# A change to a kernel

A Trainium2 kernel in Tile for eight cores. Each change is traced through the code before it is run; then its result is given, and at the end why.

## The reference

~~~python
import math
import jax, jax.numpy as jnp
from jax import lax
import numpy as np
D_MODEL = 2048
BATCH = 1
SEQ = 512
DEPTH = 1
MIX_WIDTH = D_MODEL
ATTN_WIDTH = MIX_WIDTH // 2
CONV_WIDTH = MIX_WIDTH - ATTN_WIDTH
N_HEADS = 8
HEAD_DIM = ATTN_WIDTH // N_HEADS
QK_DIM = HEAD_DIM // 2
CONV_K = 3
D_FF = ((8 * D_MODEL + 3 * 256 - 1) // (3 * 256)) * 256
N_BUCKETS = 32
MAX_DISTANCE = 128
Q_BLOCK = 128
NORM_EPS = 1e-6
SUBLN_EPS = 1e-5
IN_COLS = 3 * ATTN_WIDTH + 3 * CONV_WIDTH
kernel_name = "hybrid_diffattn_shortconv_sandwich"
def rms_norm(x, g, eps=NORM_EPS):
    xf = x.astype(jnp.float32)
    y = xf * lax.rsqrt(jnp.mean(xf * xf, axis=-1, keepdims=True) + eps)
    return (y * g.astype(jnp.float32)).astype(x.dtype)
def rel_bucket(dist):
    n = jnp.maximum(dist, 0)
    max_exact = N_BUCKETS // 2
    nf = jnp.maximum(n, max_exact).astype(jnp.float32)
    large = max_exact + (jnp.log(nf / max_exact) / math.log(MAX_DISTANCE / max_exact)
                         * (N_BUCKETS - max_exact)).astype(jnp.int32)
    large = jnp.minimum(large, N_BUCKETS - 1)
    return jnp.where(n < max_exact, n, large)
def diff_attention(q, k, v, lam, rel_bias):
    b, s = q.shape[0], q.shape[1]
    nb = s // Q_BLOCK
    scale = QK_DIM ** -0.5
    k_pos = jnp.arange(s, dtype=jnp.int32)
    q_blocks = q.reshape(b, nb, Q_BLOCK, N_HEADS, 2, QK_DIM).transpose(1, 0, 2, 3, 4, 5)
    starts = jnp.arange(nb, dtype=jnp.int32) * Q_BLOCK
    def block(args):
        q_blk, start = args
        q_pos = start + jnp.arange(Q_BLOCK, dtype=jnp.int32)
        dist = q_pos[:, None] - k_pos[None, :]
        bias = jnp.transpose(rel_bias[rel_bucket(dist)], (2, 0, 1)).astype(jnp.float32)
        logits = jnp.einsum('bqhcd,bkhcd->bhcqk', q_blk, k).astype(jnp.float32) * scale
        logits = logits + bias[None, :, None]
        logits = jnp.where(dist >= 0, logits, -jnp.inf)
        p = jax.nn.softmax(logits, axis=-1)
        w = (p[:, :, 0] - lam * p[:, :, 1]).astype(v.dtype)
        return jnp.einsum('bhqk,bkhe->bqhe', w, v)
    o = lax.map(block, (q_blocks, starts))
    return o.transpose(1, 0, 2, 3, 4).reshape(b, s, N_HEADS, HEAD_DIM)
def short_conv(h, w):
    return lax.conv_general_dilated(
        h, w[:, None, :].astype(h.dtype), window_strides=(1,),
        padding=[(CONV_K - 1, 0)], dimension_numbers=('NWC', 'WIO', 'NWC'),
        feature_group_count=h.shape[-1])
def setup_float32(seed: int = 0) -> dict:
    key = jax.random.key(0)
    ks = jax.random.split(key, 20)
    f32 = jnp.float32
    nrm = lambda k, shape, s: jax.random.normal(k, shape, f32) * s
    gain = lambda k, shape: 1.0 + 0.05 * jax.random.normal(k, shape, f32)
    return {
        "x": jax.random.normal(ks[0], (BATCH, SEQ, D_MODEL), f32),
        "w_in": nrm(ks[1], (DEPTH, D_MODEL, IN_COLS), D_MODEL ** -0.5),
        "w_out": nrm(ks[2], (DEPTH, MIX_WIDTH, D_MODEL), MIX_WIDTH ** -0.5),
        "lambda_q1": nrm(ks[3], (DEPTH, QK_DIM), 0.1),
        "lambda_k1": nrm(ks[4], (DEPTH, QK_DIM), 0.1),
        "lambda_q2": nrm(ks[5], (DEPTH, QK_DIM), 0.1),
        "lambda_k2": nrm(ks[6], (DEPTH, QK_DIM), 0.1),
        "subln_gain": gain(ks[7], (DEPTH, HEAD_DIM)),
        "conv_w": nrm(ks[8], (DEPTH, CONV_K, CONV_WIDTH), CONV_K ** -0.5),
        "conv_norm_gain": gain(ks[9], (DEPTH, CONV_WIDTH)),
        "rel_bias": nrm(ks[10], (N_BUCKETS, N_HEADS), 0.5),
        "w_gate": nrm(ks[11], (DEPTH, D_MODEL, D_FF), D_MODEL ** -0.5),
        "w_up": nrm(ks[12], (DEPTH, D_MODEL, D_FF), D_MODEL ** -0.5),
        "w_down": nrm(ks[13], (DEPTH, D_FF, D_MODEL), D_FF ** -0.5),
        "norm_mix_pre": gain(ks[14], (DEPTH, D_MODEL)),
        "norm_mix_post": gain(ks[15], (DEPTH, D_MODEL)),
        "norm_ffn_pre": gain(ks[16], (DEPTH, D_MODEL)),
        "norm_ffn_post": gain(ks[17], (DEPTH, D_MODEL)),
    }
def reference_float32(x, w_in, w_out, lambda_q1, lambda_k1, lambda_q2, lambda_k2, subln_gain,
              conv_w, conv_norm_gain, rel_bias, w_gate, w_up, w_down,
              norm_mix_pre, norm_mix_post, norm_ffn_pre, norm_ffn_post):
    b, s, _ = x.shape
    A, C = ATTN_WIDTH, CONV_WIDTH
    split_at = [A, 2 * A, 3 * A, 3 * A + C, 3 * A + 2 * C]
    for l in range(DEPTH):
        lambda_init = 0.8 - 0.6 * math.exp(-0.3 * l)
        hn = rms_norm(x, norm_mix_pre[l])
        proj = hn @ w_in[l]
        q, k, v, gate_b, gate_c, hc = jnp.split(proj, split_at, axis=-1)
        q = q.reshape(b, s, N_HEADS, 2, QK_DIM)
        k = k.reshape(b, s, N_HEADS, 2, QK_DIM)
        v = v.reshape(b, s, N_HEADS, HEAD_DIM)
        lam = (jnp.exp(jnp.sum(lambda_q1[l].astype(jnp.float32) * lambda_k1[l].astype(jnp.float32)))
               - jnp.exp(jnp.sum(lambda_q2[l].astype(jnp.float32) * lambda_k2[l].astype(jnp.float32)))
               + lambda_init)
        a = diff_attention(q, k, v, lam, rel_bias)
        a = rms_norm(a, subln_gain[l], SUBLN_EPS) * (1.0 - lambda_init)
        a = a.reshape(b, s, A)
        c = gate_b * short_conv(gate_c * hc, conv_w[l])
        c = rms_norm(c, conv_norm_gain[l])
        mix = jnp.concatenate([a, c], axis=-1) @ w_out[l]
        x = x + rms_norm(mix, norm_mix_post[l])
        hn = rms_norm(x, norm_ffn_pre[l])
        f = (jax.nn.silu(hn @ w_gate[l]) * (hn @ w_up[l])) @ w_down[l]
        x = x + rms_norm(f, norm_ffn_post[l])
    return x
_drawn_inputs = setup_float32
def setup_float32(seed=0):
    import zlib
    import numpy as np
    out = dict(_drawn_inputs(seed))
    spreads = {}
    factors = {'lambda_q1': 3.938, 'lambda_k1': 2.858, 'lambda_q2': 8.0}
    for name, (base, spread) in spreads.items():
        noise = np.random.default_rng([zlib.crc32(name.encode()), seed]).standard_normal(out[name].shape)
        drawn = base * np.exp(spread * noise) if base else spread * noise
        out[name] = __import__('jax').numpy.asarray(drawn.astype(out[name].dtype))
    for name, factor in factors.items():
        out[name] = (out[name] * factor).astype(out[name].dtype)
    return out
def setup_inputs():
    return {k: jnp.asarray(v).astype(jnp.bfloat16) for k, v in setup_float32(0).items()}
def reference(**inputs):
    out = reference_float32(**{k: v.astype(jnp.float32) for k, v in inputs.items()})
    return jax.tree.map(lambda v: v.astype(jnp.bfloat16), out)
~~~

## The kernel

This version passes the check below. Parts that the changes do not touch are left out, as marked.

~~~python
import math
import numpy as np
import ml_dtypes
import concourse.bass as bass
from concourse import mybir
BF = mybir.dt.bfloat16
F32 = mybir.dt.float32
ALU = mybir.AluOpType
ACT = mybir.ActivationFunctionType
AX = mybir.AxisListType
SYNC = mybir.DependencyInfo(mybir.DependencyClass.Sync, mybir.DependencyReason.DATA)
GROUPS = [list(range(8))]
ALL = ("core_a", "core_b", "hbm")
D = 2048
S = 512
P = 128
KT = D // P
# ... lines 18 to 25 left out
        "conv_norm_gain": (None, ALL),
    }
def _bucket(n):
    n = max(n, 0)
    if n < 16:
        return n
    v = np.float32(np.log(np.float32(n) / np.float32(16.0))) / np.float32(math.log(8.0)) * np.float32(16.0)
    return min(16 + int(v), 31)
def kernel(tc, ins, outs):
    nc = tc.nc
    out = outs[0]
    ident_np = np.eye(P, dtype=np.float32)
    anti_np = ident_np[::-1].copy()
    sel_np = np.zeros((P, 2, 32), np.float32)
    for r in range(8):
# ... lines 41 to 47 stand in the diff
            if i % 16 == j % 16:
                bsel_np[i, j] = 1.0
    oh_np = np.zeros((33, 384), np.float32)
    for m in range(384):
        dist = 255 - m
        if dist >= 0:
# ... lines 54 to 78 stand in the diff
            if len(chain) >= depth:
                tc.add_manual_dep(d.ins, chain[-depth].ins.name, SYNC, reason="bound the loads in flight")
            chain.append(d)
        def gain(nm):
            g = cp.tile([P, 256], BF, name="g_" + nm)
# ... lines 84 to 108 stand in the diff
        nc.vector.memset(rb[:], NEG)
        nc.gpsimd.dma_start(out=rb[0:32, :], in_=ins["rel_bias"][:, bass.ds(gpid, 1)])
        lamt = cp.tile([P, 4, 64], BF, name="lamt")
        for i, nm in enumerate(("lambda_q1", "lambda_k1", "lambda_q2", "lambda_k2")):
            nc.gpsimd.dma_start(out=lamt[:, i, :], in_=ins[nm].broadcast_to([P, 64]))
        cw = cp.tile([P, 3], BF, name="cw")
        nc.gpsimd.dma_start(out=cw[:], in_=ins["conv_w"][0].rearrange("k c -> c k"))
        cg = cp.tile([P, 1], BF, name="cg")
# ... lines 117 to 125 stand in the diff
            nc.sync.dma_start(out=xt[:, t, :], in_=src.rearrange("a (q f) -> q a f", q=8))
        bsel = cp.tile([P, P], F32, name="bsel")
        nc.sync.dma_start(out=bsel[:], in_=bsel_d[:])
        wo = cp.tile([P, 2, D], BF, name="wo")
        for i in range(2):
            wload(wo[:, i, :], w_out[0, bass.ds(spid * 128 + 1024 * i, 128), :])
        g_mix_post = gain("norm_mix_post")
        g_ffn_pre = gain("norm_ffn_pre")
        g_ffn_post = gain("norm_ffn_post")
        wg = cp.tile([P, KT, FF], BF, name="wg")
        wu = cp.tile([P, KT, FF], BF, name="wu")
        for c0, c1 in ((0, 256), (256, 512), (512, 704)):
            for k0 in range(0, KT, 8):
# ... lines 139 to 144 stand in the diff
        eps6 = cp.tile([P, 1], F32, name="eps6")
# ... lines 146 to 153 stand in the diff
            r = wk.tile([P, w], F32, name=name + "rs", bufs=2)
            nc.scalar.activation(r[:], ln[:], ACT.Exp, scale=-0.5)
            return r
        def rstd_pow(ssq, n, eps, name="r"):
            ms = wk.tile([P, 1], F32, name=name + "ms", bufs=2)
            nc.vector.tensor_scalar(ms[:], ssq, 1.0 / n, eps, op0=ALU.mult, op1=ALU.add)
            r = wk.tile([P, 1], F32, name=name + "rs", bufs=2)
            nc.gpsimd.tensor_tensor(r[:], ms[:], nhalf[:], op=ALU.pow)
            return r
        def row_ssq(src, name):
            junk = wk.tile([P, 256], BF, name="junk", bufs=2)
            ss = wk.tile([P, 1], F32, name=name + "ss", bufs=2)
            nc.scalar.activation(junk[:], src, ACT.Square, accum_out=ss[:])
            pb = bank(name + "pb")
            nc.tensor.matmul(pb[:, 0:1], lhsT=bsel[:], rhs=ss[:], start=True, stop=True)
            return pb[:, 0:1]
        def send(cc, sem, dst, src, **pat):
# ... lines 171 to 186 stand in the diff
                for s in range(4):
                    q = 2 * s + h
                    nc.tensor.matmul(po[32 * s:32 * s + 32, 0:256], lhsT=sel[:, h * 32:(h + 1) * 32],
# ... lines 190 to 255 stand in the diff
        v = cp.tile([P, 4, P], BF, name="v")
        u = cp.tile([P, 2 + S], F32, name="u")
        nc.vector.memset(u[:, 0:2], 0.0)
        aT = cp.tile([P, 4, P], BF, name="aT")
        cT = cp.tile([P, 4, P], BF, name="cT")
        class Plan:
            def __init__(self):
                self.now, self.side, self.n = 0.0, [], 0
            def add(self, gen, delay=0.0):
                self.side.append([self.now + delay, self.n, gen])
                self.n += 1
            def step(self, e):
                before = self.now
                try:
                    d = next(e[2])
                    if callable(d):
                        e[0] = d
                    else:
                        e[0] = self.now + d
                except StopIteration:
                    self.side.remove(e)
            def ready(self, e):
                return e[0]() if callable(e[0]) else e[0] <= self.now
            def run_ready(self):
                while True:
# ... lines 281 to 284 left out
            def dense(self, fn, cost):
                self.run_ready()
                fn()
                self.now += cost
            def until(self, cond):
                self.run_ready()
                while not cond():
                    times = [e[0] for e in self.side if not callable(e[0])]
                    assert times, "nothing left to wait for"
                    self.now = max(self.now, min(times))
                    self.run_ready()
        plan = Plan()
        done = {}
        def has(*keys):
            return lambda: all(done.get(k, 1e9) <= plan.now for k in keys)
        def mark(key, delay=0.0):
            done[key] = plan.now + delay
        def wake(delay):
            def g():
                yield delay
            plan.add(g())
        COL = 1 / 1950.0
# ... lines 307 to 325 stand in the diff
                for i in range(nt):
                    nc.tensor.transpose(pt[:, i * P:(i + 1) * P], vT[:, i * P:(i + 1) * P], ident)
# ... lines 328 to 356 stand in the diff
                yield 1.3
                pss = bank("pss")
                nc.tensor.matmul(pss[0:1, 0:n], lhsT=ones[:, 0:1], rhs=c2[:, 0:n], start=True, stop=True)
                css = wk.tile([1, 256], F32, name="css", bufs=2)
                nc.scalar.copy(css[:, 0:n], pss[0:1, 0:n])
# ... lines 362 to 368 stand in the diff
                yield 2.0
            plan.add(task())
        def attention(t):
            yield has(("qkv", t // 2))
            nk = (t + 1) * P
            qs = slice(t * P, (t + 1) * P)
            lo = max(t - 1, 0) * P
            bw = nk - lo
            s_ = [bank("s0"), bank("s1")]
            for c in range(2):
                cs = slice(64 * c, 64 * c + 64)
                nc.tensor.matmul(s_[c][:, 0:nk], lhsT=qT[cs, qs], rhs=kT[cs, 0:nk], start=True, stop=False, skip_group_check=True)
            for c in range(2):
                nc.tensor.matmul(s_[c][:, lo:nk], lhsT=anti, rhs=hank[:, 256 - bw:256], start=False, stop=True, skip_group_check=True)
            nm = wk.tile([P, 2], F32, name="nm", bufs=3)
            sm = wk.tile([P, 2], F32, name="sm", bufs=3)
            pe = wk.tile([P, 2, 512], BF, name="pe", bufs=2)
            for c in range(2):
                nc.vector.tensor_reduce(nm[:, c:c + 1], s_[c][:, 0:nk], axis=AX.X, op=ALU.max, negate=True)
                nc.scalar.activation(pe[:, c, 0:nk], s_[c][:, 0:nk], ACT.Exp, bias=nm[:, c:c + 1], accum_out=sm[:, c:c + 1])
            r = wk.tile([P, 2], F32, name="rcp", bufs=3)
            nc.vector.reciprocal(r[:], sm[:])
            f1 = wk.tile([P, 1], F32, name="f1", bufs=3)
            nc.vector.scalar_tensor_tensor(f1[:], nlam[:], sm[:, 0:1], r[:, 1:2], op0=ALU.mult, op1=ALU.mult)
            dg = wk.tile([P, P], BF, name="dg", bufs=2)
            nc.vector.tensor_scalar(dg[:], ident, f1[:, 0:1], None, op0=ALU.mult)
            yield 2.6 + 2.2 * nk / 1000
            pw = bank("pw")
            for kt in range(t + 1):
                ks = slice(kt * P, (kt + 1) * P)
                nc.tensor.matmul(pw[:, ks], lhsT=pe[:, 0, ks], rhs=ident, start=True, stop=False)
                nc.tensor.matmul(pw[:, ks], lhsT=pe[:, 1, ks], rhs=dg[:], start=False, stop=True)
            wT = wk.tile([P, 512], BF, name="wT", bufs=2)
            nc.scalar.copy(wT[:, 0:nk], pw[:, 0:nk])
            yield 0.6 + nk / 1200
            po = bank("po")
            for kt in range(t + 1):
                nc.tensor.matmul(po[:, 0:P], lhsT=wT[:, kt * P:(kt + 1) * P], rhs=v[:, kt, :], start=(kt == 0), stop=(kt == t))
            o = wk.tile([P, P], F32, name="o", bufs=2)
            nc.vector.tensor_scalar(o[:], po[:, 0:P], r[:, 0:1], None, op0=ALU.mult)
            junk = wk.tile([P, P], BF, name="junka", bufs=2)
            ss = wk.tile([P, 1], F32, name="ass", bufs=3)
            nc.scalar.activation(junk[:], o[:], ACT.Square, accum_out=ss[:])
            rr = rstd_act(ss[:], P, eps5, name="a")
            ob = wk.tile([P, P], BF, name="ob", bufs=2)
            nc.vector.tensor_scalar(ob[:], o[:], rr[:, 0:1], None, op0=ALU.mult)
            yield 2.6
            pt = bank("apt", BF)
            nc.tensor.transpose(pt[:, 0:P], ob[:], ident)
            nc.scalar.activation(aT[:, t, :], pt[:, 0:P], ACT.Copy, scale=sg8[:, 0:1])
            mark(("a", t), 0.6)
            yield 0.6
        x1 = cp.tile([P, 4, 256], F32, name="x1")
        def row_post(po, g, base, dst, name):
            junk = wk.tile([P, 256], BF, name="junk", bufs=2)
            ss = wk.tile([P, 1], F32, name=name + "ss", bufs=2)
            nc.scalar.activation(junk[:], po, ACT.Square, accum_out=ss[:])
            yield 0.8
            pb = bank(name + "pb")
            nc.tensor.matmul(pb[:, 0:1], lhsT=bsel[:], rhs=ss[:], start=True, stop=True)
            r = rstd_pow(pb[:, 0:1], D, 1e-6, name=name)
            tmp = wk.tile([P, 256], F32, name="tmp", bufs=2)
            nc.vector.scalar_tensor_tensor(tmp[:], po, r[:, 0:1], g[:], op0=ALU.mult, op1=ALU.mult)
            nc.vector.tensor_tensor(dst, tmp[:], base, op=ALU.add)
# ... lines 433 to 440 stand in the diff
                eng(mp[:, n * 512:(n + 1) * 512], pm[n][:])
            plan.now += 8 * 512 * COL
            send(c1, sem_m[t], rs[:, t, :], mp[:], rearrange="R (S a) f -> S (R a) f")
            yield 4.2
            po = sum_rows(rs[:, t, :], "m")
            plan.now += 0.3
            yield 0.0
            yield from row_post(po[:, 0:256], g_mix_post, xt[:, t, :], x1[:, t, :], "nm_")
            junk = wk.tile([P, 256], BF, name="junk", bufs=2)
            ss = wk.tile([P, 1], F32, name="n2ss", bufs=2)
            nc.scalar.activation(junk[:], x1[:, t, :], ACT.Square, accum_out=ss[:])
            yield 3.2
            pb = bank("n2pb")
            nc.tensor.matmul(pb[:, 0:1], lhsT=bsel[:], rhs=ss[:], start=True, stop=True)
            r = rstd_pow(pb[:, 0:1], D, 1e-6, name="n2_")
            hn = wk.tile([P, 256], BF, name="hn", bufs=2)
            nc.vector.scalar_tensor_tensor(hn[:], x1[:, t, :], r[:, 0:1], g_ffn_pre[:], op0=ALU.mult, op1=ALU.mult)
            yield 2.2
            pt = bank("n2pt", BF)
            for b in range(2):
                nc.tensor.transpose(pt[:, b * P:(b + 1) * P], hn[:, b * P:(b + 1) * P], ident)
            hT = wk.tile([P, 256], BF, name="hT", bufs=4)
            nc.vector.tensor_copy(hT[:], pt[:, 0:256])
            send(c1, sem_h[t], h2[:, t], hT[:], repeat="R p f -> S p R f")
            mark(("h2", t), 3.2)
            yield 3.2
        hf = cp.tile([P, 6, S], BF, name="hf")
        def ffn_up(t0, nt):
            n = nt * P
            sl = slice(t0 * P, t0 * P + n)
            def unit(m, p_, w_sb, kts):
                ms = slice(m * P, (m + 1) * P)
# ... lines 473 to 486 stand in the diff
                    nc.tensor.matmul(pu[64:128, 0:n], lhsT=wu[:, kt, 640:704], rhs=mov(h2, t0, nt, kt), start=(kt == 0), stop=(kt == KT - 1), tile_position=(0, 64), skip_group_check=True)
            plan.dense(lambda: unit2(range(KT)), 16 * n * COL)
            sv = wk.tile([P, 256], BF, name="sv", bufs=3)
            nc.scalar.activation(sv[64:128, 0:n], pg[0:64, 0:n], ACT.Silu)
            nc.vector.tensor_tensor(hf[0:64, 5, sl], pu[64:128, 0:n], sv[64:128, 0:n], op=ALU.mult)
            nc.vector.tensor_tensor(hf[64:128, 5, sl], pu[64:128, 0:n], sv[64:128, 0:n], op=ALU.mult)
# ... lines 493 to 499 stand in the diff
            def half(n):
                for m in (n, n + 2):
                    hs = slice(0, 64) if m < 2 else slice(64, 128)
                    nc.tensor.matmul(pd[m][:], lhsT=hf[hs, 5, ts_], rhs=wdl[hs, n * 512:(n + 1) * 512], start=False, stop=True, skip_group_check=True)
            for n in (0, 2, 1, 3):
                plan.dense(lambda: full(n), 5 * 512 * COL)
                if n >= 2:
                    plan.dense(lambda: half(n - 2), 512 * COL)
                    for m, eng in ((n - 2, nc.scalar.copy), (n, nc.vector.tensor_copy)):
                        eng(fp[:, m * 512:(m + 1) * 512], pd[m][:])
            send(c2, sem_f[t], rs2[:, t, :], fp[:], rearrange="R (S a) f -> S (R a) f")
            plan.add(down_post(t))
        def down_post(t):
            yield 4.2
            po = sum_rows(rs2[:, t, :], "f")
            plan.now += 0.3
            ob = wk.tile([P, 256], BF, name="outb", bufs=2)
            yield from row_post(po[:, 0:256], g_ffn_post, x1[:, t, :], ob[:], "nf_")
# ... lines 518 to 530 stand in the diff
        cc1.__exit__(None, None, None)
        wda = cp.tile([P, 5 * D + 1024], BF, name="wda", tag="big")
        wd = wda[:, 0:5 * D].rearrange("p (k f) -> p k f", k=5)
        wdl = wda[:, 5 * D:]
        wload(wdl[0:64, :], ins["w_down"][0, 640:704, 0:1024])
        wload(wdl[64:128, :], ins["w_down"][0, 640:704, 1024:2048])
        for k in range(5):
            wload(wd[:, k, :], ins["w_down"][0, k * P:(k + 1) * P, :])
        rs2 = rs
        ev = cp.tile([P, 4, D], BF, name="ev", tag="hx")
        cc2 = tc.collective(replica_groups=GROUPS, shared_outs=[rs2[:], ev[:]], sems=8)
        c2 = cc2.__enter__()
        sem_f, sem_o = c2.sems[0:4], c2.sems[4:8]
        down(0)
# ... lines 545 to 548 left out
        plan.until(lambda: not plan.side)
        cc2.__exit__(None, None, None)
~~~

## The check

Each version is built for the chip and then run in the instruction-level simulator with its race detector on. The run must end, and the outputs must be finite and agree with the reference within bounds. A version can fail by a data race, a semaphore race, a deadlock, NaN or inf, wrong values, a read of memory that it has not written, or a refusal by the build. The simulator fills memory that was never written with NaN and refuses most reads of bytes that still belong to an earlier tile. Tile gives a tile its slot at its first write; tiles of one tag take their slots in the order in which the code first writes them, while other ready work may be reordered; a deadlock over slots is found when the kernel is built.

## Change 1, to the kernel above

~~~diff
--- before.py
+++ after.py
@@ -41,7 +41,7 @@
         for a in range(16):
             for h in range(2):
                 sel_np[r * 16 + a, h, h * 16 + a] = 1.0
-    cb_np = np.concatenate([ident_np, anti_np, sel_np.reshape(P, 64), np.ones((P, P), np.float32)], axis=1)
+    cb_np = np.concatenate([anti_np, sel_np.reshape(P, 64), np.ones((P, P), np.float32)], axis=1)
     bsel_np = np.zeros((P, P), np.float32)
     for i in range(P):
         for j in range(P):
@@ -54,25 +54,21 @@
             oh_np[_bucket(dist), m] = 1.0
         else:
             oh_np[32, m] = 1.0
-    bsel2_np = np.zeros((P, P), np.float32)
-    for i in range(P):
-        bsel2_np[i, i // 8 * 8:i // 8 * 8 + 8] = 1.0
-    bsel2_d = nc.inline_tensor(bsel2_np, name="bsel2")
+    id_d = nc.inline_tensor(ident_np.astype(ml_dtypes.bfloat16), name="idf")
     cb_d = nc.inline_tensor(cb_np.astype(ml_dtypes.bfloat16), name="cbf")
     bsel_d = nc.inline_tensor(bsel_np, name="bsel")
     oh_d = nc.inline_tensor(oh_np.astype(ml_dtypes.bfloat16), name="onehot")
     bias_d = nc.dram_tensor("bias_scratch", [1, 384], BF)
     x, w_in, w_out = ins["x"], ins["w_in"], ins["w_out"]
-    spid = nc.sync.partition_id()
-    apid = nc.scalar.partition_id()
-    gpid = nc.gpsimd.partition_id()
     import contextlib
     with contextlib.ExitStack() as st:
         cp = st.enter_context(tc.sbuf_pool(name="cp", bufs=1))
         wk = st.enter_context(tc.sbuf_pool(name="wk", bufs=2))
-        ps = st.enter_context(tc.psum_pool(name="ps", bufs=8))
+        ps = st.enter_context(tc.psum_pool(name="ps", bufs=4))
         def bank(name, dtype=F32):
-            return ps.tile([P, 512 if dtype == F32 else 1024], dtype, name=name, tag="ps")
+            return ps.tile([P, 512 if dtype == F32 else 1024], dtype, name=name, tag="ps", bufs=4)
+        def acc(name):
+            return ps.tile([P, 512], F32, name=name, tag="acc", bufs=4)
         chain = []
         def wload(dst, src, depth=3):
             d = nc.sync.dma_start(out=dst, in_=src)
@@ -84,25 +80,34 @@
             src = ins[nm][0, :].rearrange("(q o f) -> q o f", q=8, o=1)
             nc.sync.dma_start(out=g[:], in_=src.broadcast_to([8, 16, 256]))
             return g
-        x0 = cp.tile([P, 4, 256], BF, name="x0")
-        for eng, pid, t0 in ((nc.sync, spid, 0), (nc.scalar, apid, 2)):
-            src = x[0].rearrange("(t r a) (q f) -> r (a q) t f", t=4, r=8, q=8)[bass.ds(pid, 1)][0]
-            eng.dma_start(out=x0[:, t0:t0 + 2, :], in_=src[:, t0:t0 + 2, :])
-        bsel2 = cp.tile([P, P], F32, name="bsel2")
-        nc.scalar.dma_start(out=bsel2[:], in_=bsel2_d[:])
-        g_pre = cp.tile([P, 256], BF, name="g_pre")
-        nc.scalar.dma_start(out=g_pre[:], in_=ins["norm_mix_pre"][0, :].rearrange("(o q f) -> o q f", q=8, o=1).broadcast_to([16, 8, 256]))
-        cb = cp.tile([P, 448], BF, name="cb")
+        ident = cp.tile([P, P], BF, name="ident")
+        nc.scalar.dma_start(out=ident[:], in_=id_d[:])
+        ident = ident[:]
+        g16 = cp.tile([KT, P], BF, name="g16")
+        nc.scalar.dma_start(out=g16[:], in_=ins["norm_mix_pre"][0, :].rearrange("(k p) -> k p", p=P))
+        xn = cp.tile([P, 4, D], BF, name="xn", tag="rs")
+        def load_x(t, c0=0, c1=D):
+            nc.sync.dma_start(out=xn[:, t, c0:c1], in_=x[0, t * P:(t + 1) * P, c0:c1])
+        load_x(0, 0, 1280)
+        load_x(0, 1280, D)
+        load_x(1)
+        spid = nc.sync.partition_id()
+        gpid = nc.gpsimd.partition_id()
+        cb = cp.tile([P, 320], BF, name="cb")
         nc.scalar.dma_start(out=cb[:], in_=cb_d[:])
-        ident, anti, sel, ones = cb[:, 0:128], cb[:, 128:256], cb[:, 256:320], cb[:, 320:448]
+        anti, sel, ones = cb[:, 0:128], cb[:, 128:192], cb[:, 192:320]
         wi = cp.tile([P, 6, KT, 128], BF, name="wi", tag="big")
         def load_wi(i, k0, k1):
             src = w_in[0, k0 * P:k1 * P, bass.ds(spid * 128 + 1024 * i, 128)]
             wload(wi[:, i, k0:k1, :], src.rearrange("(k p) f -> p k f", p=P))
-        for n_, (k0, i) in enumerate((k, i) for k in (0, 8) for i in range(3)):
-            load_wi(i, k0, k0 + 8)
-            if n_ == 2:
-                hold = len(chain)
+        for k0 in (0, 8):
+            for i in (0, 1, 2):
+                load_wi(i, k0, k0 + 8)
+        load_x(2)
+        load_x(3)
+        for k0 in (0, 8):
+            for i in (4, 5, 3):
+                load_wi(i, k0, k0 + 8)
         oh = cp.tile([33, 384], BF, name="oh")
         nc.gpsimd.dma_start(out=oh[:], in_=oh_d[:])
         rb = cp.tile([33, 1], BF, name="rb")
@@ -117,9 +122,6 @@
         nc.gpsimd.dma_start(out=cg[:], in_=ins["conv_norm_gain"].rearrange("o c -> c o"))
         sg = cp.tile([P, 1], BF, name="sg")
         nc.gpsimd.dma_start(out=sg[:], in_=ins["subln_gain"].rearrange("o c -> c o"))
-        for i in (4, 5, 3):
-            for k0 in (0, 8):
-                load_wi(i, k0, k0 + 8)
         xt = cp.tile([P, 4, 256], BF, name="xt")
         for t in range(4):
             src = x[0, bass.ds(spid * 16 + t * 128, 16), :]
@@ -139,6 +141,10 @@
                 for w_sb, nm in ((wg, "w_gate"), (wu, "w_up")):
                     src = ins[nm][0, k0 * P:(k0 + 8) * P, c0:c1]
                     wload(w_sb[:, k0:k0 + 8, c0:c1], src.rearrange("(k p) f -> p k f", p=P))
+        warm = cp.tile([P, 512], BF, name="warm")
+        nc.vector.memset(warm[:], 0.0)
+        onesf = cp.tile([P, P], F32, name="onesf")
+        nc.vector.memset(onesf[:], 1.0)
         nc.scalar.preload_act_table_set("natural_log_exp_and_others")
         nhalf = cp.tile([P, 1], F32, name="nhalf")
         nc.vector.memset(nhalf[:], -0.5)
@@ -146,8 +152,6 @@
         nc.vector.memset(eps6[:], 1e-6)
         eps5 = cp.tile([P, 1], F32, name="eps5")
         nc.vector.memset(eps5[:], 1e-5)
-        onesf = cp.tile([8, P], F32, name="onesf")
-        nc.vector.memset(onesf[:], 1.0)
         def rstd_act(ssq, n, eps, w=1, name="r"):
             ln = wk.tile([P, w], F32, name=name + "ln", bufs=2)
             nc.scalar.activation(ln[:], ssq, ACT.Ln, scale=1.0 / n, bias=eps[:, 0:1])
@@ -171,16 +175,6 @@
             inc = cc.remote_dma_broadcast_einops(dst, src, remote_sem=sem, **pat)
             cc.wait_inc(sem, inc, acquire=[dst])
             return cc.last_trigger
-        def norm_gather(src, g, cc, sem, dst, name):
-            r = rstd_act(row_ssq(src, name), D, eps6, name=name)
-            hn = wk.tile([P, 256], BF, name=name + "hn", bufs=2)
-            nc.vector.scalar_tensor_tensor(hn[:], src, r[:, 0:1], g[:], op0=ALU.mult, op1=ALU.mult)
-            pt = bank(name + "pt", BF)
-            for b in range(2):
-                nc.tensor.transpose(pt[:, b * P:(b + 1) * P], hn[:, b * P:(b + 1) * P], ident)
-            hT = wk.tile([P, 256], BF, name=name + "hT", bufs=4)
-            nc.vector.tensor_copy(hT[:], pt[:, 0:256])
-            return send(cc, sem, dst, hT[:], repeat="R p f -> S p R f")
         def sum_rows(rs, name):
             po = bank(name + "po")
             for h in range(2):
@@ -190,66 +184,71 @@
                                      rhs=rs[:, q * 256:(q + 1) * 256], start=(h == 0), stop=(h == 1),
                                      tile_position=(0, 32 * s), skip_group_check=True)
             return po
-        rs = cp.tile([P, 4, D], BF, name="rs")
-        hx = cp.tile([P, 8, 4, 256], BF, name="hx", tag="hx")
+        hx = cp.tile([P, KT, S], BF, name="hx", tag="hx")
         h2 = cp.tile([P, 4, 8, 256], BF, name="h2")
         cr = cp.tile([8, S], F32, name="cr")
-        cc1 = tc.collective(replica_groups=GROUPS, shared_outs=[hx[:], rs[:], h2[:], cr[:]], sems=14)
-        c1 = cc1.__enter__()
-        sem_x, sem_c, sem_m, sem_h = c1.sems[0:4], c1.sems[4:6], c1.sems[6:10], c1.sems[10:14]
+        bias_ps = bank("biasps")
+        c0t = cp.tile([1, 1], F32, name="c0t")
+        crow = cp.tile([1, 384], BF, name="crow")
+        hank = cp.tile([P, 256], BF, name="hank")
+        nlam = cp.tile([P, 1], F32, name="nlam")
+        sg8 = cp.tile([P, 1], F32, name="sg8")
+        cwf = cp.tile([P, 3], F32, name="cwf")
+        cgf = cp.tile([P, 1], F32, name="cgf")
+        def bias_table():
+            nc.tensor.matmul(bias_ps[0:1, 0:384], lhsT=rb[:], rhs=oh[:], start=True, stop=True)
+            nc.vector.tensor_copy(c0t[:], bias_ps[0:1, 0:1])
+            nc.vector.tensor_scalar(crow[:], bias_ps[0:1, 0:384], c0t[:, 0:1], None, op0=ALU.subtract)
+            nc.gpsimd.dma_start(out=bias_d[:], in_=crow[:])
+            nc.gpsimd.dma_start(out=hank[:], in_=bass.AP(bias_d, 0, [[1, P], [1, 256]]))
+        def small_values():
+            lp = cp.tile([P, 2, 64], F32, name="lp")
+            nc.vector.tensor_tensor(lp[:, 0, :], lamt[:, 0, :], lamt[:, 1, :], op=ALU.mult)
+            nc.vector.tensor_tensor(lp[:, 1, :], lamt[:, 2, :], lamt[:, 3, :], op=ALU.mult)
+            ls = cp.tile([P, 2], F32, name="ls")
+            nc.vector.tensor_reduce(ls[:], lp[:], axis=AX.X, op=ALU.add)
+            le = cp.tile([P, 2], F32, name="le")
+            nc.scalar.activation(le[:], ls[:], ACT.Exp)
+            nc.vector.scalar_tensor_tensor(nlam[:], le[:, 1:2], -0.2, le[:, 0:1], op0=ALU.add, op1=ALU.subtract)
+            nc.vector.tensor_scalar(sg8[:], sg[:], 0.8, None, op0=ALU.mult)
+            nc.vector.tensor_copy(cwf[:], cw[:])
+            nc.vector.tensor_copy(cgf[:], cg[:])
+        gT = cp.tile([P, KT], F32, name="gT")
         ss0 = cp.tile([P, 4], F32, name="ss0")
-        for t in range(4):
-            junk = wk.tile([P, 256], BF, name="junk", bufs=2)
-            nc.scalar.activation(junk[:], x0[:, t, :], ACT.Square, accum_out=ss0[:, t:t + 1])
-        pb0 = bank("pb0")
-        nc.tensor.matmul(pb0[:, 0:4], lhsT=bsel2[:], rhs=ss0[:], start=True, stop=True)
-        r0 = rstd_act(pb0[:, 0:4], D, eps6, w=4, name="r0")
-        hn0 = cp.tile([P, 4, 256], BF, name="hn0")
-        hT0 = cp.tile([P, 4, 2, 8, 16], BF, name="hT0")
-        for g in range(2):
-            pt = bank("pt0", BF)
-            for t in (2 * g, 2 * g + 1):
-                nc.vector.scalar_tensor_tensor(hn0[:, t, :], x0[:, t, :], r0[:, t:t + 1], g_pre[:], op0=ALU.mult, op1=ALU.mult)
-                for b in range(2):
-                    o = (t - 2 * g) * 256 + b * P
-                    nc.tensor.transpose(pt[:, o:o + P], hn0[:, t, b * P:(b + 1) * P], ident)
-            cpy = nc.vector.tensor_copy if g else nc.scalar.copy
+        R = cp.tile([P, S], F32, name="R")
+        R2 = cp.tile([P, S], F32, name="R2")
+        def xpose(t):
+            ts_ = slice(t * P, (t + 1) * P)
+            for k0, k1 in ((0, 4), (4, 10), (10, 16)):
+                n = (k1 - k0) * P
+                pt = bank("xpt", BF)
+                for k in range(k0, k1):
+                    nc.tensor.transpose(pt[:, (k - k0) * P:(k - k0 + 1) * P], xn[:, t, k * P:(k + 1) * P], ident)
+                if k0 == 0:
+                    for k in range(k0, k1):
+                        nc.scalar.activation(hx[:, k, ts_], pt[:, (k - k0) * P:(k - k0 + 1) * P], ACT.Copy, scale=gT[:, k:k + 1])
+                else:
+                    nc.vector.tensor_tensor(hx[:, k0:k1, ts_], pt[:, 0:n].rearrange("p (k f) -> p k f", f=P),
+                                            gT[:, k0:k1].rearrange("p (k o) -> p k o", o=1).broadcast_to([P, k1 - k0, P]), op=ALU.mult)
+        def xstat(t):
+            junk = wk.tile([P, D], BF, name="xjunk", tag="mp", bufs=2)
+            nc.scalar.activation(junk[:], xn[:, t, :], ACT.Square, accum_out=ss0[:, t:t + 1])
+        def xrms(g):
+            sl = slice(g * 256, g * 256 + 256)
+            dgs = wk.tile([P, 256], F32, name="dgs", bufs=1)
             for i in range(2):
-                t = 2 * g + i
-                cp_ins = nc.vector.tensor_copy(hT0[:, t], pt[:, i * 256:(i + 1) * 256].rearrange("p (b a q) -> p b q a", b=2, a=16))
-            if g == 0:
-                for d in chain[hold:hold + 3]:
-                    tc.add_manual_dep(d.ins, cp_ins.ins.name, SYNC, reason="the gather goes first")
-            send(c1, sem_x[g], hx[:, :, 2 * g:2 * g + 2], hT0[:, 2 * g:2 * g + 2].rearrange("p t b q a -> p (t b q a)"), repeat="R p (t f) -> S p R t f", sizes={"t": 2})
-        pb_ = bank("biasps")
-        nc.tensor.matmul(pb_[0:1, 0:384], lhsT=rb[:], rhs=oh[:], start=True, stop=True)
-        c0t = cp.tile([1, 1], F32, name="c0t")
-        nc.vector.tensor_copy(c0t[:], pb_[0:1, 0:1])
-        crow = cp.tile([1, 384], BF, name="crow")
-        nc.vector.tensor_scalar(crow[:], pb_[0:1, 0:384], c0t[:, 0:1], None, op0=ALU.subtract)
-        nc.gpsimd.dma_start(out=bias_d[:], in_=crow[:])
-        hank = cp.tile([P, 256], BF, name="hank")
-        nc.gpsimd.dma_start(out=hank[:], in_=bass.AP(bias_d, 0, [[1, P], [1, 256]]))
-        lp = cp.tile([P, 2, 64], F32, name="lp")
-        nc.vector.tensor_tensor(lp[:, 0, :], lamt[:, 0, :], lamt[:, 1, :], op=ALU.mult)
-        nc.vector.tensor_tensor(lp[:, 1, :], lamt[:, 2, :], lamt[:, 3, :], op=ALU.mult)
-        ls = cp.tile([P, 2], F32, name="ls")
-        nc.vector.tensor_reduce(ls[:], lp[:], axis=AX.X, op=ALU.add)
-        le = cp.tile([P, 2], F32, name="le")
-        nc.scalar.activation(le[:], ls[:], ACT.Exp)
-        nlam = cp.tile([P, 1], F32, name="nlam")
-        nc.vector.scalar_tensor_tensor(nlam[:], le[:, 1:2], -0.2, le[:, 0:1], op0=ALU.add, op1=ALU.subtract)
-        sg8 = cp.tile([P, 1], F32, name="sg8")
-        nc.vector.tensor_scalar(sg8[:], sg[:], 0.8, None, op0=ALU.mult)
-        cwf = cp.tile([P, 3], F32, name="cwf")
-        nc.vector.tensor_copy(cwf[:], cw[:])
-        cgf = cp.tile([P, 1], F32, name="cgf")
-        nc.vector.tensor_copy(cgf[:], cg[:])
+                nc.vector.tensor_scalar(dgs[:, i * P:(i + 1) * P], ident, ss0[:, 2 * g + i:2 * g + i + 1], None, op0=ALU.mult)
+            pr = bank("xr")
+            nc.tensor.matmul(pr[:, 0:256], lhsT=onesf[:], rhs=dgs[:], start=True, stop=True)
+            ln = wk.tile([P, 256], F32, name="xln", bufs=1)
+            nc.scalar.activation(ln[:], pr[:, 0:256], ACT.Ln, scale=1.0 / D, bias=eps6[:, 0:1])
+            nc.scalar.activation(R[:, sl], ln[:], ACT.Exp, scale=-0.5)
+            nc.scalar.activation(R2[:, sl], ln[:], ACT.Exp, scale=-1.0)
         def mov(h, t0, nt, kt):
             q, b = divmod(kt, 2)
             off = b * 128 + q * 16
             if h is hx:
-                return h[:, :, t0:t0 + nt, off:off + 16].rearrange("p r t a -> p t r a")
+                return h[:, kt, t0 * P:(t0 + nt) * P]
             return h[:, t0:t0 + nt, :, off:off + 16]
         qT = cp.tile([P, S], BF, name="qT")
         kT = cp.tile([P, S], BF, name="kT")
@@ -307,19 +306,26 @@
         def mm_units(units, n):
             for u in units:
                 plan.dense(u, n * COL)
-        def proj_qkv(t0, nt):
+        def pieces(p_of, ws, t0, nt, kn):
+            n = nt * P
+            def unit(i, p_, k0):
+                for kt in range(k0, k0 + kn):
+                    nc.tensor.matmul(p_, lhsT=wi[:, i, kt, :], rhs=mov(hx, t0, nt, kt), start=(kt == 0), stop=(kt == KT - 1), skip_group_check=True)
+            for k0 in range(0, KT, 8):
+                for i in ws:
+                    for k in range(k0, k0 + 8, kn):
+                        yield lambda i=i, k=k: unit(i, p_of[i], k)
+        def proj_qkv(t0, nt, kn=8):
             n = nt * P
             sl = slice(t0 * P, t0 * P + n)
-            pq, pk, pv = bank("pq"), bank("pk"), bank("pv")
-            def unit(kt):
-                for i, p_ in ((0, pq), (1, pk), (2, pv)):
-                    nc.tensor.matmul(p_[:, 0:n], lhsT=wi[:, i, kt, :], rhs=mov(hx, t0, nt, kt), start=(kt == 0), stop=(kt == KT - 1))
-            for kt in range(KT):
-                plan.dense(lambda: unit(kt), 3 * n * COL)
-            nc.scalar.activation(qT[:, sl], pq[:, 0:n], ACT.Copy, scale=0.125)
-            nc.vector.tensor_copy(kT[:, sl], pk[:, 0:n])
+            qk, pv = acc("pqk"), acc("pv")
+            p_of = {0: qk[:, 0:n], 1: qk[:, 256:256 + n], 2: pv[:, 0:n]}
+            for fn in pieces(p_of, (0, 1, 2), t0, nt, kn):
+                yield fn, kn * n * COL
+            nc.vector.scalar_tensor_tensor(qT[:, sl], p_of[0], 0.125, R[:, sl], op0=ALU.mult, op1=ALU.mult)
+            nc.vector.tensor_tensor(kT[:, sl], p_of[1], R[:, sl], op=ALU.mult)
             vT = wk.tile([P, 256], BF, name="vT", bufs=2)
-            nc.scalar.copy(vT[:, 0:n], pv[:, 0:n])
+            nc.vector.tensor_tensor(vT[:, 0:n], p_of[2], R[:, sl], op=ALU.mult)
             def vtask():
                 yield 1.2
                 pt = bank("vpt", BF)
@@ -328,29 +334,26 @@
                 nc.vector.tensor_copy(v[:, t0:t0 + nt, :], pt[:, 0:n])
                 mark(("qkv", t0 // 2))
             plan.add(vtask())
-        def proj_conv(t0, nt):
+        def proj_conv(t0, nt, kn=8):
             n = nt * P
             g = t0 // 2
             o = t0 * P
-            pc, ph, pg = bank("pgc"), bank("phc"), bank("pgb")
-            def unit(i, p_, kts):
-                for kt in kts:
-                    nc.tensor.matmul(p_[:, 0:n], lhsT=wi[:, i, kt, :], rhs=mov(hx, t0, nt, kt), start=(kt == 0), stop=(kt == KT - 1))
-            def stream(i, p_):
-                for k0 in range(0, KT, 4):
-                    plan.dense(lambda: unit(i, p_, range(k0, k0 + 4)), 4 * n * COL)
-            stream(4, pc)
-            gc = wk.tile([P, 256], F32, name="gc", bufs=2)
-            nc.scalar.copy(gc[:, 0:n], pc[:, 0:n])
-            stream(5, ph)
-            nc.vector.tensor_tensor(u[:, 2 + o:2 + o + n], ph[:, 0:n], gc[:, 0:n], op=ALU.mult)
-            y = wk.tile([P, 256], F32, name="y", bufs=2)
-            nc.vector.tensor_scalar(y[:, 0:n], u[:, 2 + o:2 + o + n], cwf[:, 2:3], None, op0=ALU.mult)
-            nc.vector.scalar_tensor_tensor(y[:, 0:n], u[:, 1 + o:1 + o + n], cwf[:, 1:2], y[:, 0:n], op0=ALU.mult, op1=ALU.add)
-            nc.vector.scalar_tensor_tensor(y[:, 0:n], u[:, o:o + n], cwf[:, 0:1], y[:, 0:n], op0=ALU.mult, op1=ALU.add)
-            stream(3, pg)
+            sl = slice(o, o + n)
+            ch, pg = acc("pch"), acc("pgb")
+            p_of = {4: ch[:, 0:n], 5: ch[:, 256:256 + n], 3: pg[:, 0:n]}
+            for j, fn in enumerate(pieces(p_of, (4, 5, 3), t0, nt, kn)):
+                if j == 5 * 8 // kn:
+                    gc = wk.tile([P, 256], F32, name="gc", bufs=2)
+                    nc.vector.tensor_tensor(gc[:, 0:n], p_of[4], R2[:, sl], op=ALU.mult)
+                    nc.vector.tensor_tensor(u[:, 2 + o:2 + o + n], p_of[5], gc[:, 0:n], op=ALU.mult)
+                    y = wk.tile([P, 256], F32, name="y", bufs=2)
+                    nc.vector.tensor_scalar(y[:, 0:n], u[:, 2 + o:2 + o + n], cwf[:, 2:3], None, op0=ALU.mult)
+                    nc.vector.scalar_tensor_tensor(y[:, 0:n], u[:, 1 + o:1 + o + n], cwf[:, 1:2], y[:, 0:n], op0=ALU.mult, op1=ALU.add)
+                    nc.vector.scalar_tensor_tensor(y[:, 0:n], u[:, o:o + n], cwf[:, 0:1], y[:, 0:n], op0=ALU.mult, op1=ALU.add)
+                    nc.gpsimd.tensor_tensor(y[:, 0:n], y[:, 0:n], R[:, sl], op=ALU.mult)
+                yield fn, kn * n * COL
             c = wk.tile([P, 256], F32, name="c", bufs=2)
-            nc.vector.tensor_tensor(c[:, 0:n], pg[:, 0:n], y[:, 0:n], op=ALU.mult)
+            nc.vector.tensor_tensor(c[:, 0:n], p_of[3], y[:, 0:n], op=ALU.mult)
             c2 = wk.tile([P, 256], BF, name="c2", bufs=2)
             nc.scalar.activation(c2[:, 0:n], c[:, 0:n], ACT.Square)
             def task():
@@ -362,7 +365,7 @@
                 send(c1, sem_c[g], cr[:, o:o + n], css[:, 0:n], repeat="R p f -> S (R p) f")
                 yield 2.6
                 pr = bank("pr")
-                nc.tensor.matmul(pr[:, 0:n], lhsT=onesf[:], rhs=cr[:, o:o + n], start=True, stop=True)
+                nc.tensor.matmul(pr[:, 0:n], lhsT=onesf[0:8, :], rhs=cr[:, o:o + n], start=True, stop=True)
                 rr = rstd_act(pr[:, 0:n], 1024, eps6, w=256, name="c")
                 nc.vector.scalar_tensor_tensor(cT[:, t0:t0 + nt, :].rearrange("p t f -> p (t f)"), c[:, 0:n], cgf[:, 0:1], rr[:, 0:n], op0=ALU.mult, op1=ALU.mult)
                 mark(("c", g), 2.0)
@@ -433,8 +436,9 @@
         def mix(t):
             yield has(("a", t), ("c", t // 2))
             mp = wk.tile([P, D], BF, name="mp", tag="mp", bufs=2)
-            pm = [bank("pm") for _ in range(4)]
+            pm = []
             for n in range(4):
+                pm.append(bank("pm"))
                 for i, l in ((0, aT), (1, cT)):
                     nc.tensor.matmul(pm[n][:], lhsT=l[:, t, :], rhs=wo[:, i, n * 512:(n + 1) * 512], start=(i == 0), stop=(i == 1))
                 eng = nc.vector.tensor_copy if n % 2 else nc.scalar.copy
@@ -473,14 +477,14 @@
                 for kt in kts:
                     nc.tensor.matmul(p_[:, 0:n], lhsT=w_sb[:, kt, ms], rhs=mov(h2, t0, nt, kt), start=(kt == 0), stop=(kt == KT - 1))
             for m in range(5):
-                pg, pu = bank("pg"), bank("pu")
+                pg, pu = acc("pg"), acc("pu")
                 for w_sb, p_ in ((wg, pg), (wu, pu)):
                     for k0 in range(0, KT, 4):
                         plan.dense(lambda: unit(m, p_, w_sb, range(k0, k0 + 4)), 4 * n * COL)
                 sv = wk.tile([P, 256], BF, name="sv", bufs=3)
                 nc.scalar.activation(sv[:, 0:n], pg[:, 0:n], ACT.Silu)
                 nc.vector.tensor_tensor(hf[:, m, sl], pu[:, 0:n], sv[:, 0:n], op=ALU.mult)
-            pg, pu = bank("pg"), bank("pu")
+            pg, pu = acc("pg"), acc("pu")
             def unit2(kts):
                 for kt in kts:
                     nc.tensor.matmul(pg[0:64, 0:n], lhsT=wg[:, kt, 640:704], rhs=mov(h2, t0, nt, kt), start=(kt == 0), stop=(kt == KT - 1), tile_position=(0, 0), skip_group_check=True)
@@ -493,7 +497,7 @@
         def down(t):
             ts_ = slice(t * P, (t + 1) * P)
             fp = wk.tile([P, D], BF, name="fp", tag="mp", bufs=2)
-            pd = [bank("pd") for _ in range(4)]
+            pd = [acc("pd") for _ in range(4)]
             def full(n):
                 for k in range(5):
                     nc.tensor.matmul(pd[n][:], lhsT=hf[:, k, ts_], rhs=wd[:, k, n * 512:(n + 1) * 512], start=(k == 0), stop=False, skip_group_check=True)
@@ -518,13 +522,60 @@
             send(c2, sem_o[t], ev[:, t], ob[:], repeat="R (q a) f -> S (R a) (q f)", sizes={"q": 8})
             nc.sync.dma_start(out=out[0, t * P:(t + 1) * P, :], in_=ev[:, t])
         order = st.enter_context(tc.manual_schedule(engines={mybir.EngineType.PE}))
-        for t in range(4):
-            plan.add(attention(t))
-            plan.add(mix(t))
-        proj_qkv(0, 2)
-        proj_qkv(2, 2)
-        proj_conv(0, 2)
-        proj_conv(2, 2)
+        pw_ = bank("warm")
+        for _ in range(7):
+            nc.tensor.matmul(pw_[:], lhsT=warm[:, 0:P], rhs=warm[:], start=True, stop=True)
+        gps = bank("gps", BF)
+        nc.tensor.transpose(gps[:, 0:KT], g16[:], ident[0:KT, 0:KT])
+        nc.vector.tensor_copy(gT[:], gps[:, 0:KT])
+        xpose(0)
+        xpose(1)
+        bias_table()
+        xstat(0)
+        xstat(1)
+        xrms(0)
+        small_values()
+        plan.now = 7.0
+        for j, (fn, cost) in enumerate(proj_qkv(0, 2)):
+            plan.now = max(plan.now, 6.6 + 1.456 * j)
+            plan.dense(fn, cost)
+        plan.add(attention(0))
+        plan.add(attention(1))
+        plan.until(lambda: plan.now > 16.0)
+        xpose(2)
+        xpose(3)
+        xstat(2)
+        xstat(3)
+        xrms(1)
+        rs = cp.tile([P, 4, D], BF, name="rs", tag="rs")
+        cc1 = tc.collective(replica_groups=GROUPS, shared_outs=[rs[:], h2[:], cr[:]], sems=10)
+        c1 = cc1.__enter__()
+        sem_c, sem_m, sem_h = c1.sems[0:2], c1.sems[2:6], c1.sems[6:10]
+        plan.now += 3.0
+        conv0, qkv1 = proj_conv(0, 2), proj_qkv(2, 2, kn=4)
+        j, left = 0, True
+        while j < 6 or left:
+            if j < 6 and (plan.now >= 18.0 + 1.456 * j or not left):
+                fn, cost = next(conv0)
+                j += 1
+            else:
+                nx = next(qkv1, None)
+                if nx is None:
+                    left = False
+                    continue
+                fn, cost = nx
+            plan.dense(fn, cost)
+            if j == 6:
+                j = 7
+                assert next(conv0, None) is None
+        plan.add(mix(0))
+        plan.add(mix(1))
+        plan.add(attention(2))
+        plan.add(attention(3))
+        for fn, cost in proj_conv(2, 2, kn=4):
+            plan.dense(fn, cost)
+        plan.add(mix(2))
+        plan.add(mix(3))
         plan.until(has(("h2", 0), ("h2", 1)))
         ffn_up(0, 2)
         plan.until(has(("h2", 2), ("h2", 3)))
~~~

### Trace

1. The hunks, in diff order.
 - `cb_np` loses `ident_np`. `bsel2_d`, `spid`, `apid` and `gpid` are removed at the top, and `id_d` is added.
 - The PSUM pool becomes two tags of 4 banks each, "ps" and "acc".
 - `x0`, `bsel2` and `g_pre` go. `ident`, `g16` and `xn` (tag "rs") arrive, and `cb` shrinks to 320 columns. The `load_x` and `load_wi` order changes.
 - `warm` and a `[P, P]` `onesf` are added. `norm_gather` goes.
 - `hx` becomes a local `[P, KT, S]`. `bias_table`, `small_values`, `xpose`, `xstat` and `xrms` are added, and `mov` changes for `hx`.
 - `pieces`, `proj_qkv` and `proj_conv` become generators. q/k share one acc tile, and so do gate_c/hc.
 - `mix` takes its `pm` banks one at a time. The FFN and `down` use `acc`.
 - The driver is rewritten. `cc1` is entered later, with `rs`, `h2`, `cr` and 10 semaphores.

2. Constants. `cb_np` is now 128 + 64 + 128 = 320 columns, and the slices `cb[:, 0:128], cb[:, 128:192], cb[:, 192:320]` agree. `ident` has its own load from `id_d`. `spid` is still defined before `load_wi` uses it, `gpid` before the `rel_bias` load, and no printed line uses `apid` any more. This closes.

3. SBUF. Bytes added: `ident` 256, `g16` 256, `warm` 1024, `gT` 64, `R` 2048, `R2` 2048, `dgs` 1024, `xln` 1024, together 7744. `xn` shares the 16384 bytes of `rs`, and `xjunk` shares "mp". Growth is about 192 bytes, so no space sum is called for.

4. PSUM space. 4 + 4 banks of 2 KiB fill the 8 banks exactly. `xpt` in BF holds at most 6·128 = 768 of 1024 columns, which is one bank. Legal.

5. Operands of the new instructions. `xpose` reads one PSUM input and a broadcast SBUF `gT`, and writes `hx` in SBUF. The gpsimd multiply of `y` by `R` has only SBUF operands. `gps` transposes a `[16, 128]` tile with `ident[0:KT, 0:KT]` to 128 × 16. `onesf[0:8, :]` matches the 8 partitions of `cr`. All pass.

6. Algebra of the deferred norm. `hx` holds x·g without the row factor. `onesf.T @ dgs` with a diagonal `dgs` gives the row sum of squares in every partition, so `R` is the rstd and `R2` its square. q, k and v are multiplied by `R`. `gc` takes `R2`, so `u` is gate_c·hc fully normalised per token before the shifts, and `y` takes `R` for gate_b. This is correct if the raw projections are.

7. Do `xn` and `rs`, sharing one slot, collide? `rs = cp.tile(..., tag="rs")` follows `xpose(3)` and `xstat(3)`, the last readers of `xn`. `cc1` is entered after that, with `rs[:]` in `shared_outs`. The first use of `c1` is in the conv task, and `conv0` is first advanced after `cc1.__enter__()`. No printed line accesses the tile early.

8. Slot cycles in "ps". Attention holds `s0` and `s1`, freed by the max on Vector and the exp on Scalar without further PE work. `pw`, `apt` and `xpt` are freed by copies. `pm` is now taken one at a time, each freed by its copy. Only `po` in `row_post` waits on a later matmul (`pb`). Blocking needs four `po` tiles open at once before any `pb`. Each mix advances the plan by 8·512/1950 = 2.1 before its send, while the `po` window is about 0.8, so four open together is not indicated.

9. "acc" slots. `proj_qkv(0, 2)` takes 2, freed by Vector reads that need `R`, whose matmul in `xrms(0)` precedes them in PE order. `conv0` and `qkv1` then take 2 each. `proj_conv(2, 2)` takes the next 2. No cycle.

10. Plan arithmetic. The six qkv pieces start at max(7.0, 6.6 + 1.456·j). The last ends near 13.88 + 1.05 = 14.93, and `vtask` then sets 16.13, so `until(now > 16.0)` has a time to wait for. The `conv0` middle block is at j == 5·8//8 = 5 and, with kn=4, at j == 10. In both cases pieces 4 and 5 have been issued through kt 15. The generator ends after the sixth piece, as the assert wants.

11. Accumulation groups within one bank. `p_of = {0: qk[:, 0:n], 1: qk[:, 256:256 + n], 2: pv[:, 0:n]}` with n = 256 puts q in columns 0–255 and k in columns 256–511 of the same 2 KiB bank, on all 128 partitions. Each unit uses `start=(kt == 0)`. The order is `for k0 in range(0, KT, 8): for i in ws`. By hand with kn=8:
 - piece 0: i=0, kt 0–7; kt 0 starts, the bits of columns 0–255 are set, kt 1–7 add.
 - piece 1: i=1, kt 0–7; kt 0 starts again in the same bank.
 - piece 2: i=2 in `pv`.
 - piece 3: i=0, kt 8–15, all with start false.
 - pieces 4 and 5: i=1 and i=2, kt 8–15.
 Does the start of piece 1 harm the open group of piece 0? The Trainium skill's page "PSUM — Partial Sum Buffer" states that a first matmul clears the written bits of the whole 2 KiB bank on the quadrants written, whichever columns it writes, and that a later matmul without that flag overwrites where the bit is clear. So piece 1 kt 0 clears the bits of columns 0–255 while their data stays. Piece 3 kt 8 then finds clear bits and overwrites the q partial sum of kt 0–7; kt 9–15 add to that.

12. Result of step 11: q keeps only kt 8–15, half of the 2048-long contraction. k is whole, because no start follows its own in that bank, and v has a bank to itself. PE order is fixed by `manual_schedule`, and all these writes are on one engine, so this holds on every schedule. `skip_group_check=True` stands on each of these matmuls, and the same page says that no error is raised.

13. With kn=4, used by `qkv1`: i=0 kt 0–7 in two pieces, then i=1 kt 0 starts, then i=0 kt 8 overwrites. Same loss.

14. `proj_conv` has the same layout: `4: ch[:, 0:n], 5: ch[:, 256:256 + n]`, order (4, 5, 3). gate_c loses kt 0–7 in both halves of the sequence. The old code gave each projection its own bank, so no second start hit an open group there.

15. Are these values finite, and is the damage visible? The kept half is an ordinary sum, so no NaN arises and the bytes are written. Half of the contraction is about half the variance of q and gate_c, with a different direction. The softmax logits change, and the conv product changes by an O(1) relative amount that the later conv norm cannot undo, since the error is not a common scale. Both feed `mix` and then `x1`.

16. Other shared-bank use. `acc("pg")` and `acc("pu")` in the FFN are separate banks, and `pd` takes four banks. No further open group meets a second `start` on its own bank and quadrants.

17. Weighing. Space, operands, slots, the `rs` handover and the plan loop close on printed lines. The one fault is the second `start` inside a bank whose first group is still open, in q/k and in gate_c/hc. It is certain on every schedule, silent under `skip_group_check=True`, and involves no race. The forecast is a run that ends with finite outputs well away from the reference.

Verdict before the run: it gives wrong values (chance of passing: 5 in 100).

### Result

The version gave wrong values.

~~~text
AssertionError: relative error 6.100271e-01 > 2e-2
assert 0.6100271001688832 < 0.02
~~~

## Trying a fix

Steps 11 to 14 found the fault: `start=(kt == 0)` for i=1 and i=5 clears the bits of q and gate_c in the shared bank. The lost kt 0–7 explain the relative error 6.100271e-01 against 2e-2. While groups are open together in one bank and the same quadrants, only the first may start.

~~~diff
--- before.py
+++ after.py
@@ -311,5 +311,5 @@
             def unit(i, p_, k0):
                 for kt in range(k0, k0 + kn):
-                    nc.tensor.matmul(p_, lhsT=wi[:, i, kt, :], rhs=mov(hx, t0, nt, kt), start=(kt == 0), stop=(kt == KT - 1), skip_group_check=True)
+                    nc.tensor.matmul(p_, lhsT=wi[:, i, kt, :], rhs=mov(hx, t0, nt, kt), start=(kt == 0 and i not in (1, 5)), stop=(kt == KT - 1), skip_group_check=True)
             for k0 in range(0, KT, 8):
                 for i in ws:
~~~

The start of i=0 or i=4 clears the whole bank before i=1 or i=5 arrives, with kn=8 and kn=4 alike. The latter's kt 0 finds clear bits in columns 256–511 and overwrites; later tiles add. i=2 and i=3 keep their own starts. Slots, space and order stay as they were. The remaining risk is a second fault, such as in the handover from `xn` to `rs`, which the value error may have hidden. Chance of passing: 88 in 100.

The patched version passed the check.

The run confirms that one start per bank is enough, for q/k and for gate_c/hc, since the `start` condition is all that the patch alters; the patched version was not run on a chip. It cures the fault and adds no order. The shared banks, the interleaving and kn=4 all stay, so nothing of the change is given up. The handover from `xn` to `rs` passed in the same run.

## Why change 1 failed

The rule comes from the Trainium skill's page "PSUM — Partial Sum Buffer": of interleaved groups in disjoint columns of one bank, the first matmul issued there carries the start, and the other group's first matmul overwrites because its bits are already clear. Before the change a bank per projection (`pq`, `pk`, `pc`, `ph`) protected these lines. The page measured the loss on trn2 silicon, so a chip would return wrong numbers too (not run).

The trace in hindsight. The forecast before change 1 was right. Step 11 decided it by tracing the second start in the shared bank; steps 13 and 14 rightly extend it to kn=4 and to gate_c/hc.

Step 8 is false at "the `po` window is about 0.8": after `sum_rows` comes `plan.now += 0.3`, then `yield 0.0`, then `yield 0.8`, so the bank is held at least 1.1 of plan time before `pb`. That minimum is still below 2.1, but work issued in between can make a hold longer. Its "Only `po`" and "four `po` tiles" are false too: `s0` is released only after its `anti` matmul, which is issued behind the first write of `s1`, so three open `po` tiles and `s0` would already block. The step also leans on `run_ready`, whose loop body is left out.

The patched version built and passed, so the conclusions of steps 7 to 9 on the `rs` handover and the slots held for that version, and the check saw no second fault.

To carry over. When a change packs two accumulation groups into column halves of one PSUM bank and interleaves them, list every `start` in issue order. A later start on the same quadrants makes the open group's next matmul overwrite. While the groups are open together, only the first matmul issued in that bank and those quadrants may carry it. Ending one group before the next starts also keeps the sums, and so, on trn2, does a memset of the region to zero with no start on any of the matmuls.
